# A change to a kernel

A Trainium2 kernel in raw Bass. Each change is traced through the code before it is run; then its result is given, and at the end why.

## The inputs

From the reference program:

~~~python
D_MODEL = 1024
BATCH = 1
SEQ = 512
DEPTH = 1
FOURIER_GROUPS = 4
FOURIER_WIDTH = D_MODEL // 2
FOURIER_GROUP_DIM = FOURIER_WIDTH // FOURIER_GROUPS
MLA_HEADS = 8
QK_NOPE_DIM = 64
QK_ROPE_DIM = 32
V_HEAD_DIM = (D_MODEL // 2) // MLA_HEADS
Q_LORA_RANK = 384
KV_LORA_RANK = 256
Q_BLOCK = 128
ROPE_THETA = 10000.0
D_FF = 2816
NORM_EPS = 1e-6
N_ADA = 9
W_IN_COLS = FOURIER_WIDTH + Q_LORA_RANK + KV_LORA_RANK + QK_ROPE_DIM + 2 * D_MODEL
SPLIT_1 = FOURIER_WIDTH
SPLIT_2 = SPLIT_1 + Q_LORA_RANK
SPLIT_3 = SPLIT_2 + KV_LORA_RANK
SPLIT_4 = SPLIT_3 + QK_ROPE_DIM
HEAD_DIM = 64
NSA_HEADS = 8
NSA_KV = 2
DSA_HEADS = 8
IDX_HEADS = 4
IDX_DIM = 64
CMP_LEN = 32
CMP_STRIDE = 16
CMP_HIDDEN = 2 * HEAD_DIM
SLC_LEN = 64
SLC_TOPN = 16
WIN = 512
DSA_TOPK = 256
D_FF_2 = 4 * D_MODEL
D_MIX = (NSA_HEADS + DSA_HEADS) * HEAD_DIM
EPS = 1e-6
SLC_Q_BLOCK = 16
NEG = -1e30
NSA_COLS = [NSA_HEADS * HEAD_DIM] + [NSA_KV * HEAD_DIM] * 6 + [NSA_HEADS * 3]
D_IN = sum(IN_COLS)
def setup_inputs(seed=0):
    out = dict(first_inputs(seed))
    for name, value in second_inputs(seed + 1).items():
        if name != "x":
            out[name + "_2"] = value
    return out
def setup_inputs(seed=0):
    import zlib
    import numpy as np
    out = dict(_drawn_inputs(seed))
    spreads = {}
    factors = {'ada_b': 4.127,
     'ffn1_norm': 8.0,
     'mix_norm': 8.0,
     'q_norm': 8.0,
     'w_q_up': 8.0,
     'kv_norm': 8.0,
     'w_kv_up': 4.817,
     'w_mla_out': 4.517,
     'ffn2_norm': 8.0,
     'b_ada_2': 3.469,
     'g_pre_mix_2': 4.467,
     'g_post_mix_2': 8.0,
     'g_pre_ffn_2': 8.0,
     'g_post_ffn_2': 8.0,
     'cmp_pe_k_2': 8.0,
     'cmp_pe_v_2': 56.514,
     'cmp_w1_k_2': 3.105,
     'cmp_w2_k_2': 3.165}
    for name, (base, spread) in spreads.items():
        noise = np.random.default_rng([zlib.crc32(name.encode()), seed]).standard_normal(out[name].shape)
        drawn = base * np.exp(spread * noise) if base else spread * noise
        out[name] = __import__('jax').numpy.asarray(drawn.astype(out[name].dtype))
    for name, factor in factors.items():
        out[name] = (out[name] * factor).astype(out[name].dtype)
    return out
~~~

## The kernel

This version passes the check below. Parts that the changes do not touch are left out, as marked.

~~~python
from contextlib import ExitStack
import numpy as np
import concourse.bass as bass
from concourse import mybir
F32 = mybir.dt.float32
F32R = mybir.dt.float32r
I32 = mybir.dt.int32
ALU = mybir.AluOpType
ACT = mybir.ActivationFunctionType
AX = mybir.AxisListType.X
P = 128
D = 1024
T = 512
NC = D // P
NQ = T // P
D_FF = 2816
D_FF_2 = 4096
FOURIER, Q_RANK, KV_RANK, ROPE_1 = 512, 384, 256, 32
MLA_HEADS, NOPE, V_DIM = 8, 64, 64
QK = NOPE + ROPE_1
NSA_HEADS, NSA_KV, HD = 8, 2, 64
IDX_HEADS = 4
CMP_LEN, CMP_STRIDE = 32, 16
N_CMP = (T - CMP_LEN) // CMP_STRIDE + 1
TOPK = min(256, T // 4)
NEG = -1e30
TAKEN = -3e38
EPS = 1e-6
START = 3
SLOT = 2048
N_VEC = 16
IN_Q = FOURIER
IN_KV = IN_Q + Q_RANK
IN_KR = IN_KV + KV_RANK
IN_GATE = IN_KR + ROPE_1
I2 = dict(qn=0, kc=512, vc=640, ks=768, vs=896, kw=1024, vw=1152, gl=1280, qd=1304, kd=1816, vd=1880,
          qi=1944, ki=2200, wi=2264)
ITERS = (6, 5)
FFN_TILES = 2 * sum(ITERS) + 16
W_FFN1 = 0
W_MIX = W_FFN1 + FFN_TILES
W_DFT_D = W_MIX + 5
W_DFT_S = W_DFT_D + 1
W_FO = W_DFT_S + 2
W_QUP = W_FO + 2
W_KVUP = W_QUP + 2
W_GATE = W_KVUP + 1
W_MLA = W_GATE + 8
W_OUT = W_MLA + 2
W_FFN2 = W_OUT + 4
W_IN2 = W_FFN2 + FFN_TILES
W_CMP = W_IN2 + 10
W_OUT2 = W_CMP + 4
W_FFN3 = W_OUT2 + 4
N_TILES = W_FFN3 + 32
ADA_1 = 9 * D // 256
ADA_STEPS = ADA_1 + 6 * D // 256
ADA_STEPS_1 = 38
START_STEPS = (0, 4, 1, 5, 2, 6, 3, 7)
ADA_START = len(START_STEPS)
ROWS = ADA_START // 2
K_ID, K_R64, K_R96, K_CAUSAL, K_CADD, K_CMUL, K_FREQ = 0, 128, 256, 352, 864, 992, 1120
K_COLS = 1122
V_FFN1, V_MIX, V_FFN2, V_FINAL, V_QN, V_KVN, V_ADA1 = 0, 8, 16, 24, 32, 35, 37
V_ADA2, V_PREMIX, V_POSTMIX, V_PREFFN, V_POSTFFN = 128, 176, 184, 192, 200
V_PE = 256
A_FFN1, A_MIX, A_FFN2, A_PREMIX, A_POSTMIX, A_PREFFN, A_POSTFFN, A_G1, A_G3 = range(0, 72, 8)
X_INIT, X_F1A, X_F1B, X_MIX, X_F2A, X_F2B, X_FINAL, X_ATT, X_END = range(0, 72, 8)
def constants():
# ... lines 70 to 86 left out
    k[NOPE:QK, K_FREQ] = np.tile(f1.astype(np.float32), 2)
    f2 = (10000.0 ** (-np.arange(32) / 32)).astype(np.float32)
    k[:, K_FREQ + 1] = np.tile(f2, 4)
# ... lines 90 to 95 left out
def build(nc, a, out):
# ... lines 97 to 99 left out
    def place(name, shape, dt=F32, at=None):
        n = 4 * int(np.prod(shape[1:]))
        if at is None:
            at = used[0]
            used[0] += -(-n // 32) * 32
        return nc.alloc_sbuf_tensor_at(name, shape, dt, offset=at)
    def sem(name):
        return ctx.enter_context(nc.semaphore(name))
    raw = place("raw", [P, 2, SLOT])
    w_hi = place("w_hi", [P, 2, SLOT], F32R)
    w_lo = place("w_lo", [P, 2, SLOT], F32R)
    xT = place("xT", [P, NC, T])
    h_hi = place("h_hi", [P, NC, T], F32R)
    h_lo = place("h_lo", [P, NC, T], F32R)
# ... lines 114 to 128 left out
    KB = 1024
    def at(kb):
        assert arena + kb * KB <= end, kb
        return int(arena + kb * KB)
# ... lines 133 to 147 left out
    u_hi = place("u_hi", [P, 4, T], F32R, at=at(46))
    u_lo = place("u_lo", [P, 4, T], F32R, at=at(54))
# ... lines 150 to 198 left out
    ps = ctx.enter_context(nc.psum_tensor("ps", [P, 8, 512], F32))
# ... lines 200 to 205 left out
    split_done = sem("split_done")
# ... lines 207 to 221 left out
    win_mm, win_hi, win_free = sem("win_mm"), sem("win_hi"), sem("win_free")
# ... lines 223 to 227 left out
    gate_mm, gate_done, yb_mm, yb_read, yb_sum, yb_hi, yb_lo = (
        sem(s) for s in ("gate_mm", "gate_done", "yb_mm", "yb_read", "yb_sum", "yb_hi", "yb_lo"))
    wo_mm = sem("wo_mm")
# ... lines 231 to 240 left out
    DIRECT = (4, 6)
    def added(i, m):
        return 8 * i + m + 1 - sum(d < i for d in DIRECT)
    def last_added(i):
        return added(i, 6 if i in DIRECT else 7)
    block = ctx.enter_context(nc.Block())
    def start_ada(q):
        return ada_more[:, q - 2] if 2 <= q < 7 else ada[:, q % 2]
    def w2d(w):
        return w.rearrange("o (k p) m -> p (o k) m", p=P)
# ... lines 251 to 253 left out
        def whole(src):
            return [(src, 0, src.shape[2], 0)], src.shape[1], src.shape[2]
# ... lines 256 to 269 left out
        def parts(*names):
            loads, c = [], 0
            for name, n in names:
                first = I2[name] if isinstance(name, str) else I2[name[0]] + name[1]
                loads.append((w_in2[:, :, first:first + n], c, n, 0))
                c += n
            return loads, NC, c
# ... lines 277 to 295 left out
    for n in range(N_TILES):
        loads_before[n % 2] += len(plan[n][0]) if n in plan else 1
        arrived[n] = 16 * loads_before[n % 2]
    def slot(t, n, kc, cols):
        return t[:, n % 2, 0:kc * cols].rearrange("p (k c) -> p k c", c=cols)
    def ffn_tiles(i):
        w = (W_FFN1, W_FFN2)[i]
        gate_w, up_w, down_w = (w2d(a[f"ffn{i + 1}_w_{s}"]) for s in ("gate", "up", "down"))
        halves, it0 = [], 0
        for iters in ITERS:
            halves.append((w, it0, iters))
            w += 2 * iters + 8
            it0 += iters
        return halves, gate_w, up_w, down_w
    def signal(ins, s, i, per, tiles=1):
        ins.then_inc(tile_used, tiles) if i % per == per - 1 else ins.then_inc(s, 1)
    def wait_product(eng, s, i, per, n0, tiles=1, before=0):
        if i % per == per - 1:
            eng.wait_ge(tile_used, n0 + (i // per + 1) * tiles)
        else:
            eng.wait_ge(s, before + i // per * (per - 1) + i % per + 1)
    ROT2 = [(W_IN2 + j, c) for j in (0, 1, 4, 5) for c in (0, 1)] + [(W_IN2 + 6, 0)]
    ROT2 += [(W_IN2 + j, c) for j in (7, 8, 9) for c in (0, 1)]
    def wait_rot2(eng, i):
        if ROT2[i][1]:
            eng.wait_ge(tile_used, ROT2[i][0] + 1)
        else:
            eng.wait_ge(rp_mm, 6 + sum(1 - last for _, last in ROT2[:i + 1]))
    @block.sync
    def _(sp):
        sp.dma_start(kst[:, 0:P], a["kst"][:, 0:P]).then_inc(id_in, 16)
        x_rows = a["x"].rearrange("o (c p) d -> p (o c) d", p=P)
        for j in range(4):
            c = slice(2 * P * j, 2 * P * j + 2 * P)
            sp.dma_start(x_nat[:, :, c], x_rows[:, :, c]).then_inc(x_in[j], 16)
        def ada_rows(s):
            w, c = (a["ada_w"], 256 * s) if s < ADA_1 else (a["w_ada_2"], 256 * (s - ADA_1))
            return w.rearrange("o (p j) n -> p (o j) n", j=NC), c
        def load_ada(s):
            w, c = ada_rows(s)
            if s == ADA_START:
                sp.wait_ge(row_summed, 1)
            else:
                sp.wait_ge(ada_summed, s - 1 - ROWS)
            sp.dma_start(ada[:, s % 2], w[:, :, c:c + 256]).then_inc(ada_in[s % 2], 16)
        def load_tile(n):
            loads, kc, cols = plan[n]
            sp.wait_ge(split_done, n - 1)
            for src, c0, m, p0 in loads:
                sp.dma_start(slot(raw, n, kc, cols)[p0:p0 + src.shape[0], :, c0:c0 + m], src).then_inc(raw_in[n % 2], 16)
        def load_gu(n0, i, w, it0, u, first=False):
            if not first:
                sp.wait_ge(split_done, n0 + 2 * i + u - 1)
            src = w[:, :, bass.ds((i + it0) * 256, 256)]
            sp.dma_start(slot(raw, n0 + u, NC, 256), src).then_inc(raw_in[(n0 + u) % 2], 16)
        def load_down(n0, w, k0, kc, j, u):
            n = n0 + 2 * j + u
            sp.wait_ge(split_done, n - 1)
            sp.dma_start(slot(raw, n, kc, 256), w[:, k0 + u * kc:k0 + u * kc + kc, 256 * j:256 * j + 256]).then_inc(raw_in[n % 2], 16)
        for i in range(2):
            halves, gate_w, up_w, down_w = ffn_tiles(i)
            for half, (n0, it0, iters) in enumerate(halves):
                i0 = 0
                s0 = (ADA_START, ADA_START + 16, 38, 50)[2 * i + half]
                if n0 == 0:
                    sp.wait_ge(c_in, 32)
                    sp.wait_ge(vec_in, 16 * N_VEC)
                    for q, s in enumerate(START_STEPS):
# ... lines 364 to 367 left out
                        if q in (1, 5):
                            load_gu(0, 0, (gate_w, up_w)[q == 5], 0, int(q == 5), first=True)
                    sp.dma_start(kst[:, P:K_COLS], a["kst"][:, P:K_COLS]).then_inc(kst_in, 16)
                    load_ada(s0)
# ... lines 372 to 382 left out
                for j in range(4):
                    for u in range(2):
                        load_down(n0 + 2 * iters, down_w, 2 * it0, kc, j, u)
                    if i == 0 and j % 2 == 0:
                        for u in range(2):
                            load_ada(s0 + 2 * iters + j + u)
# ... lines 389 to 391 left out
            else:
                for n in range(W_IN2, W_FFN3):
                    load_tile(n)
                    if n == W_CMP:
                        for j, name in enumerate(("cmp_w2_k_2", "cmp_w2_k_2", "cmp_w2_v_2")):
                            sp.wait_ge(split_done, n)
                            sp.dma_start(w2sb[:, j, :], a[name].rearrange("o p d -> p (o d)")).then_inc(w2_in, 16)
        up_w, down_w = w2d(a["w_up_2"]), w2d(a["w_down_2"])
        for half in range(2):
            n0 = W_FFN3 + 16 * half
            with sp.Fori(0, 4) as it:
                for u in range(2):
                    sp.wait_ge(split_done, it * 2 + (n0 + u - 1))
                    src = up_w[:, :, bass.ds(it * 512 + (2048 * half + 256 * u), 256)]
                    sp.dma_start(slot(raw, n0 + u, NC, 256), src).then_inc(raw_in[(n0 + u) % 2], 16)
            for j in range(4):
                for u in range(2):
# ... lines 409 to 415 left out
    def _(pool):
        def split(n, kc, cols, i=0, per=0, first=False, rows=P):
            size = kc * cols
            src, hi, lo = (t[0:rows, n % 2, 0:size] for t in (raw, w_hi, w_lo))
            pool.wait_ge(raw_in[n % 2], i * (8 * per) + arrived[n])
            if not first:
                pool.wait_ge(tile_used, i * per + (n - 1))
            pool.tensor_tensor(hi[:, 0:8], src[:, 0:8], ones[:, 0:8], ALU.mult)
# ... lines 424 to 427 left out
            for q in range(4):
                c = slice(q * quarter, q * quarter + quarter)
                last = pool.tensor_tensor(lo[:, c], src[:, c], hi[:, c].bitcast(F32), ALU.subtract)
            last.then_inc(split_done, 1)
        def split_down(n0, kc):
            with pool.Fori(0, 4) as j:
                for u in range(2):
                    split(n0 + u, kc, 256, j, 2)
        for i in range(2):
            for n0, it0, iters in ffn_tiles(i)[0]:
                if n0 == 0:
                    pool.wait_ge(set_up, 1)
                    split(0, NC, 256, first=True)
                    split(1, NC, 256, first=True)
                with pool.Fori(1 if n0 == 0 else 0, iters) as it:
                    for u in range(2):
# ... lines 444 to 453 left out
    def mla_units():
        return [dict(q=(lambda h, qc: q_all[:, h, P * qc:P * qc + P]), k=(lambda h, n: k_all[:, h, 0:n]), h=h,
                     width=lambda qc: T, mask=None, gate=None, scale=QK ** -0.5,
                     v=(lambda h, c: v_all[:, c, P * (h // 2):P * (h // 2) + P]), at=V_DIM * (h % 2), col=V_DIM * h,
                     added=0, last=True) for h in range(MLA_HEADS)]
    def half_of(t, h, c=None):
        r = HD * (h % 2)
        return t[r:r + HD] if c is None else t[r:r + HD, c]
    def causal_mask(qc):
        return kst[:, K_CAUSAL + T - P * (qc + 1):K_CAUSAL + T]
    SCORE_AT = [None, 0, 256, 640]
    def dsa_mask(qc):
        return causal_mask(0) if qc == 0 else score[:, SCORE_AT[qc]:SCORE_AT[qc] + P * (qc + 1)]
# ... lines 467 to 485 left out
    ATT = [dict(units=mla_units(), t0=0, u0=0, c0=0, o=o_nat1, p=p1, small=small1),
           dict(units=block2_units(), t0=4 * MLA_HEADS, u0=MLA_HEADS, c0=4, o=o_nat2, p=p2, small=small2)]
    B_S, B_T, B_O, B_PAIR = (0, 1, 2), (3, 5), (6, 7), 4
    pt = sq
    def finished_pair(att, u):
        if 0 <= u < len(att["units"]):
            x = att["units"][u]
            if x["last"] and x["h"] % 2 == 1:
                return pairs_done(att["units"], u) - 1
        return None
    def pairs_done(units, u):
        return sum(x["last"] and x["h"] % 2 == 1 for x in units[:u + 1])
    @block.tensor
    def _(pe):
        def mm3(o, wh, wl, xh, xl, start, stop):
            pe.matmul(o, wh, xh, start=start, stop=False)
            pe.matmul(o, wh, xl, start=False, stop=False)
            return pe.matmul(o, wl, xh, start=False, stop=stop)
        def group(o, n, kc, cols, c0, m, xh, xl, k0=0, start=True, stop=True):
            wh, wl = slot(w_hi, n, kc, cols), slot(w_lo, n, kc, cols)
            for k in range(kc):
                last = mm3(o, wh[:, k, c0:c0 + m], wl[:, k, c0:c0 + m], xh[:, k0 + k], xl[:, k0 + k],
                           start and k == 0, stop and k == kc - 1)
            return last
        def pair_of_groups(banks, n, h_ready, first_done=None):
            wh, wl = slot(w_hi, n, NC, 256), slot(w_lo, n, NC, 256)
            for k in range(NC):
                pe.wait_ge(h_lo_done, h_ready + k + 1)
                for m in range(2):
                    c = slice(P * m, P * m + P)
                    last = mm3(ps[:, banks[m]], wh[:, k, c], wl[:, k, c], h_hi[:, k], h_lo[:, k], k == 0, k == NC - 1)
                    if first_done is not None and k == NC - 1 and m == 0:
                        last.then_inc(first_done, 1)
            return last
        def norm_sum(i):
            if i:
                pe.wait_ge(n_std, i)
            if i in DIRECT:
                for m in range(NC):
                    pe.wait_ge(n_sq, 8 * i + m + 1)
                    last = pe.matmul(ps[:, B_NORM], ones[:], sq[:, m % 2], start=m == 0, stop=m == NC - 1)
                    last.then_inc(n_acc if m < NC - 1 else n_sum, 1)
                return
            pe.wait_ge(n_acc, added(i, 7))
            pe.matmul(ps[:, B_NORM], ones[:], sq_sum[:], start=True, stop=True).then_inc(n_sum, 1)
        def ada_mm_step(s, i=0, per=0, col=None):
            pe.wait_ge(ada_summed, i * per + (s + 1 - ROWS))
            for half in range(2):
                c = 2 * s + half
                o = ps[:, B_ADA, c:c + 1] if per == 0 else ps[:, B_ADA, bass.ds(i * (2 * per) + c, 1)]
                last = pe.matmul(o, ada_sum[:, s % 2, P * half:P * half + P], ones[:, 0:1], start=True, stop=True)
            last.then_inc(ada_mm, 1)
# ... lines 538 to 553 left out
        def start_row(pair):
            if pair == 0:
                pe.wait_ge(c_ready, 1)
            else:
                pe.wait_ge(row_ready, pair)
            pe.wait_ge(start_in[2 * pair], 16)
            for j in range(NC):
                last = pe.matmul(ps[0:1, 7, 0:256], cT[:, 0, j:j + 1], start_ada(2 * pair)[:, j], start=j == 0, stop=j == NC - 1)
            last.then_inc(row_summed, 1)
        def start_columns(pair):
            if pair:
                pe.wait_ge(mod_read, pair)
            for q, ready in ((0, row_ready), (1, ada_summed)):
                pe.wait_ge(ready, pair + 1)
                rows = slice(0, (1, P)[q])
                for half in range(2):
                    c = 2 * START_STEPS[2 * pair + q] + half
                    last = pe.matmul(ps[:, B_ADA, c:c + 1], ada_sum[rows, q, P * half:P * half + P], ones[rows, 0:1],
                                     start=True, stop=True)
                last.then_inc(ada_mm, 1)
        def first_gates(pair):
            wh, wl = slot(w_hi, 0, NC, 256), slot(w_lo, 0, NC, 256)
            pe.wait_ge(split_done, 1)
            for k in (2 * pair, 2 * pair + 1):
                pe.wait_ge(h_lo_done, k + 1)
                for m in range(2):
                    c = slice(P * m, P * m + P)
                    last = mm3(ps[:, m], wh[:, k, c], wl[:, k, c], h_hi[:, k], h_lo[:, k], k == 0, k == NC - 1)
            return last
        for pair in range(4):
# ... lines 584 to 592 left out
        def gate_up(i, half, it, tiles=(0, 1)):
# ... lines 594 to 597 left out
            for u in tiles:
                pe.wait_ge(split_done, it * 2 + (n0 + u + 1))
                pe.wait_ge((f["silu"], f["hid"])[u], it * 2 + (2 * it0 + START))
                if half:
# ... lines 602 to 605 left out
        def run_ffn(i):
            f = ffn[i]
            halves = ffn_tiles(i)[0]
            for half, (n0, it0, iters) in enumerate(halves):
                s0 = (ADA_START, ADA_START + 16, 38, 50)[2 * i + half]
                x0 = ((X_F1A, X_F1B), (X_F2A, X_F2B))[i][half]
                pe.wait_ge(mod_read, (4, 5, 7, 7)[2 * i + half])
                first = i == 0 and half == 0
                if first:
                    gate_up(0, 0, 0, tiles=(1,))
                with pe.Fori(int(first), iters) as it:
                    gate_up(i, half, it)
                pe.wait_ge(f["silu"], 2 * (it0 + iters) + START)
                n1 = n0 + 2 * iters
                with pe.Fori(0, 2) as jj:
                    for jo in range(2):
                        pe.wait_ge(x_ready, jj * 4 + (x0 + 2 * jo - 2))
                        for u in range(2):
                            n = n1 + 2 * jo + u
                            pe.wait_ge(split_done, jj * 4 + (n + 1))
                            pe.wait_ge(f["hid"], 2 * it0 + iters * (u + 1) + START)
                            for m in range(2):
                                last = group(ps[:, 2 * jo + m], n, iters, 256, P * m, P, g_hi, g_lo,
                                             k0=iters * u, start=u == 0, stop=u == 1)
                            last.then_inc(tile_used, 1)
                    if i == 0:
                        pe.wait_ge(mod_read, 5)
                        for u in range(2):
                            ada_mm_step(s0 + 2 * iters + u, jj, 2)
        run_ffn(0)
        norm_sum(1)
        def win_group(g, n, kc, cols, c0, m, xh, xl):
            if g >= 4:
                pe.wait_ge(win_free, g - 3)
            return group(ps[0:m, g % 4], n, kc, cols, c0, m, xh, xl)
        g = 0
        for j, outs in enumerate((((0, P), (P, P)), ((0, P), (P, P)), ((0, P), (64, QK)), ((0, P), (P, P)), ((0, P), (P, P)))):
            n = W_MIX + j
            pe.wait_ge(split_done, n + 1)
            if j == 0:
                signal(pair_of_groups((0, 1), n, 8, win_mm), win_mm, 1, 2)
                g = 2
                continue
            for c0, m in outs:
                last = win_group(g, n, NC, plan[n][2], c0, m, h_hi, h_lo)
                signal(last, win_mm, g, 2)
                g += 1
        for i, (b, s) in enumerate(((B_NORM, sq_sum), (B_NORM2, sq_sum2))):
            pe.wait_ge(l_acc, (3, 5)[i])
            pe.matmul(ps[:, b], ones[:], s[:], start=True, stop=True).then_inc(l_sum, 1)
        n = W_DFT_D
        pe.wait_ge(split_done, n + 1)
        ch, cl = slot(w_hi, n, 1, 256)[:, 0], slot(w_lo, n, 1, 256)[:, 0]
        for gr in range(4):
            for sp2 in range(2):
                pe.wait_ge(win_free, g - 3)
                if sp2 == 0:
                    pe.wait_ge(win_free, 7 + gr)
                for c in range(2):
                    s = slice(P * (2 * sp2 + c), P * (2 * sp2 + c) + P)
                    last = mm3(ps[:, g % 4, 256 * c:256 * c + 256], u_hi[:, gr, s], u_lo[:, gr, s], ch, cl, True, True)
                signal(last, win_mm, g - 10, 8)
                g += 1
        pe.wait_ge(win_free, 18)
        for j in range(2):
            pe.wait_ge(split_done, W_DFT_S + j + 1)
            th, tl = slot(w_hi, W_DFT_S + j, 4, T), slot(w_lo, W_DFT_S + j, 4, T)
            for gr in range(4):
                for c in range(NQ):
                    lo = (a_lo_0, a_lo_1)[c // 2][:, c % 2, gr, P * j:P * j + P]
                    last = mm3(ps[:, (g + gr) % 4], a_hi[:, c, gr, P * j:P * j + P], lo, th[:, c], tl[:, c],
                               j == 0 and c == 0, j == 1 and c == NQ - 1)
                if j == 1:
                    signal(last, win_mm, gr, 4)
                elif gr == 3:
                    last.then_inc(tile_used, 1)
        g += 4
        for j in range(2):
            n = W_FO + j
            pe.wait_ge(split_done, n + 1)
            for m in range(4):
                pe.wait_ge(win_free, max(g - 3, 22))
                signal(group(ps[:, g % 4], n, 4, 512, P * m, P, u_hi, u_lo), win_mm, m, 4)
                g += 1
        pe.wait_ge(win_free, 30)
        pe.wait_ge(l_lo_done, 5)
        def rot(r, lhs, rows, src):
            pe.wait_ge(rp_raw, r + 1)
            if r >= 2:
                pe.wait_ge(rp_out, r - 1)
            pe.matmul(ps[0:rows, 2 + r % 2], lhs, src[0:rows, r % 2], start=True, stop=True).then_inc(rp_rot, 1)
        pe.wait_ge(kst_in, 16)
        R96 = kst[0:QK, K_R96:K_R96 + QK]
        for r in range(10):
            if 1 <= r <= 8:
                h = r - 1
                if h % 4 == 0:
                    pe.wait_ge(split_done, W_QUP + h // 4 + 1)
                if r >= 3:
                    pe.wait_ge(rp_raw, r - 1)
                signal(group(ps[0:QK, r % 2], W_QUP + h // 4, 3, 4 * QK, QK * (h % 4), QK, ln_hi, ln_lo), rp_mm, h, 4)
            if r >= 1:
                rot(r - 1, R96, QK, rp_raw1)
        n = W_KVUP
        pe.wait_ge(split_done, n + 1)
        pe.wait_ge(l_std, 2)
        for h in range(MLA_HEADS):
            if h >= 3:
                pe.wait_ge(kv_ev, h - 2)
            group(ps[0:NOPE, 5 + h % 3], n, 2, 1024, P * h, NOPE, ln_hi, ln_lo, k0=3).then_inc(kv_mm, 1)
        vh, vl = (slot(t, n, 2, 1024).rearrange("p k (h c) -> p k h c", c=P) for t in (w_hi, w_lo))
        for c in range(NQ):
            i = MLA_HEADS + c
            pe.wait_ge(kv_ev, i - 2)
            for k in range(2):
                s = slice(P * c, P * c + P)
                last = mm3(ps[:, 5 + i % 3], ln_hi[:, 3 + k, s], ln_lo[:, 3 + k, s],
                           vh[:, k, :, NOPE:P], vl[:, k, :, NOPE:P], k == 0, k == 1)
            signal(last, kv_mm, i, MLA_HEADS + NQ)
        def attention(att):
            units, t0, u0 = att["units"], att["t0"], att["u0"]
            steps = 4 * len(units)
            def scores(t):
                x, qc = units[t // 4], t % 4
                if t >= 3:
                    pe.wait_ge(at_exp, t0 + t - 2)
                w = x["width"](qc)
                pe.matmul(ps[:, B_S[t % 3], 0:w], x["q"](x["h"], qc), x["k"](x["h"], w),
                          start=True, stop=True).then_inc(at_s, 1)
            def transposes(t):
                x, qc = units[t // 4], t % 4
                pe.wait_ge(at_exp, t0 + t + 1)
                if t >= 2:
                    pe.wait_ge(at_ev, t0 + t - 1)
                for c in range(x["width"](qc) // P):
                    last = pe.transpose(ps[:, B_T[t % 2], P * c:P * c + P],
                                        att["p"][:, t % 3, P * c:P * c + P], ident)
                last.then_inc(at_tr, 1)
            def values(t):
                u, qc = t // 4, t % 4
                x = units[u]
                pe.wait_ge(at_ev, t0 + t + 1)
                if qc == 0 and u >= 2:
                    pe.wait_ge(at_o, u0 + u - 1)
                n = x["width"](qc) // P
                for c in range(n):
                    last = pe.matmul(ps[:, B_O[u % 2], P * qc:P * qc + P], pt[:, t % 2, P * c:P * c + P],
                                     x["v"](x["h"], c), start=c == 0, stop=c == n - 1)
                last.then_inc(at_pv, 1)
            def turn_pair(u):
                pair = finished_pair(att, u)
                if pair is None:
                    return
                x = units[u]
                if x["added"]:
                    pe.wait_ge(at_sum, x["added"])
                else:
                    pe.wait_ge(at_o, u0 + u + 1)
                if pair:
                    pe.wait_ge(o_lo_done, att["c0"] + pair)
                for qc in range(NQ):
                    last = pe.transpose(ps[:, B_PAIR, P * qc:P * qc + P],
                                        att["o"][:, qc, x["col"] - HD:x["col"] + HD], ident)
                last.then_inc(at_pt, 1)
            for t in range(steps + 7):
                if t < steps:
                    scores(t)
                if 2 <= t < steps + 2:
                    transposes(t - 2)
                if 4 <= t < steps + 4:
                    values(t - 4)
                if t % 4 == 2:
                    turn_pair(t // 4 - 2)
        pe.wait_ge(rp_out, 9)
        pe.wait_ge(kv_ev, MLA_HEADS + NQ)
        pe.wait_ge(kr_copied, 8)
        attention(ATT[0])
        for i in range(16):
            n = W_GATE + i // 2
            if i % 2 == 0:
                pe.wait_ge(split_done, n + 1)
            if i >= 4:
                pe.wait_ge(gate_done, i - 3)
            last = group(ps[:, i % 4], n, NC, 256, P * (i % 2), P, h_hi, h_lo)
            signal(last, gate_mm, i, 2)
        pe.wait_ge(o_lo_done, 4)
        for i in range(8):
            n = W_MLA + i // 4
            if i % 4 == 0:
                pe.wait_ge(split_done, n + 1)
            pe.wait_ge(gate_done, 13 + i) if i < 4 else pe.wait_ge(yb_read, i - 3)
            signal(group(ps[:, i % 4], n, 4, 512, P * (i % 4), P, o_hi, o_lo), yb_mm, i, 4)
        pe.wait_ge(yb_lo, 8)
        for i in range(8):
            n = W_OUT + i // 2
            if i % 2 == 0:
                pe.wait_ge(split_done, n + 1)
            pe.wait_ge(yb_read, 5 + i) if i < 4 else pe.wait_ge(x_ready, X_MIX + i - 3)
            signal(group(ps[:, i % 4], n, NC, 256, P * (i % 2), P, h_hi, h_lo), wo_mm, i, 2)
        norm_sum(2)
        run_ffn(1)
        norm_sum(3)
        norm_sum(4)
        R64 = kst[:, K_R64:K_R64 + P]
        pend = [None]
        r = [0]
        def flush():
            if pend[0] is not None:
                rot(9 + pend[0], R64, P, rp_raw2)
                pend[0] = None
        def proj(n, half):
            i = 9 + r[0]
            pe.wait_ge(rp_raw, i - 1)
            signal(group(ps[:, i % 2], n, NC, 256, P * half, P, h_hi, h_lo), rp_mm, half, 2)
            flush()
            pend[0] = r[0]
            r[0] += 1
        def next_tile(n):
            pe.wait_ge(split_done, n + 1)
        n = W_IN2
        next_tile(n)
        pe.wait_ge(rp_raw, 9)
        signal(pair_of_groups((1, 0), n, 24, rp_mm), rp_mm, 1, 2)
        rot(9, R64, P, rp_raw2)
        pend[0], r[0] = 1, 2
        n = W_IN2 + 1
        next_tile(n)
        for c in range(2):
            proj(n, c)
        flush()
        next_tile(W_IN2 + 3)
        for c in range(NQ):
            s = slice(P * c, P * c + P)
            for j, (cols, c0) in enumerate(((256, 0), (92, 256))):
                th, tl = slot(w_hi, W_IN2 + 2 + j, NC, cols), slot(w_lo, W_IN2 + 2 + j, NC, cols)
                if j == 0 and c >= 2:
                    pe.wait_ge(nat_ev, c - 1)
                for k in range(NC):
                    last = mm3(ps[:, 6 + c % 2, c0:c0 + cols], h_hi[:, k, s], h_lo[:, k, s], th[:, k], tl[:, k],
                               k == 0, k == NC - 1)
            signal(last, nat_mm, c, NQ, tiles=2)
        pe.wait_ge(rp_out, 9 + 4)
        pe.wait_ge(nat_ev, 4)
# ... lines 849 to 863 left out
        pe.wait_ge(ix_relu, 11)
        group(ps[:, 6], n, NC, 256, P, P, h_hi, h_lo).then_inc(tile_used, 1)
        for j in range(3):
            next_tile(W_IN2 + 7 + j)
# ... lines 868 to 870 left out
        for j in range(2):
            pe.wait_ge(blk_lo_done, j + 1)
            pe.wait_ge(vc_ev, 1)
            for u in range(2):
                n = W_CMP + 2 * j + u
                next_tile(n)
                wh, wl = slot(w_hi, n, 16, P), slot(w_lo, n, 16, P)
                for l in range(16):
                    bh, bl = (t[:, 16 * u + l].rearrange("p g n -> p (g n)") for t in (blk_hi, blk_lo))
                    last = mm3(ps[0:2 * 32, (5, 7)[j], 0:P], bh, bl, wh[:, l], wl[:, l],
                               u == 0 and l == 0, u == 1 and l == 15)
                last.then_inc(tile_used, 1)
        for j in range(2):
# ... lines 884 to 888 left out
        for gr in range(2):
# ... lines 890 to 921 left out
        for i in range(8):
# ... lines 923 to 925 left out
            if i >= 4:
                pe.wait_ge(y_ready, i - 3)
            signal(group(ps[:, i % 4], n, NC, 256, P * (i % 2), P, h_hi, h_lo), wo2_mm, i, 2)
        norm_sum(5)
        norm_sum(6)
        for half in range(2):
            n0 = W_FFN3 + 16 * half
            with pe.Fori(0, 4) as it:
                for u in range(2):
                    pe.wait_ge(split_done, it * 2 + (n0 + u + 1))
                    pe.wait_ge(f3["relu"], it * 4 + (16 * half - 2 + 2 * u + START))
                    if half:
# ... lines 938 to 941 left out
            with pe.Fori(0, 2) as jj:
                for jo in range(2):
                    pe.wait_ge(y_ready, jj * 4 + (8 * half + 8 + 2 * jo - 2))
                    for u in range(2):
                        n = n1 + 2 * jo + u
                        pe.wait_ge(split_done, jj * 4 + (n + 1))
                        pe.wait_ge(f3["hid"], 16 * half + 8 * (u + 1) + START)
                        for m in range(2):
                            last = group(ps[:, 2 * jo + m], n, NC, 256, P * m, P, g_hi, g_lo,
                                         k0=8 * u, start=u == 0, stop=u == 1)
                        last.then_inc(tile_used, 1)
        norm_sum(7)
        for m in range(NC):
# ... lines 955 to 959 left out
            last.then_inc(out_tr, 1)
    def norm_squares(act, i, ready, first, src):
        for m in range(NC):
            act.wait_ge(ready, first + m + 1)
            if m >= 2:
                act.wait_ge(n_acc, added(i, m - 2))
            elif i:
                act.wait_ge(n_acc, last_added(i - 1))
            act.activation(sq[:, m % 2], src[:, m], ACT.Square).then_inc(n_sq, 1)
    def norm_root(act, i):
        act.wait_ge(n_sum, i + 1)
        if i:
            act.wait_ge(n_rb, i)
        act.activation(std[:], ps[:, B_NORM], ACT.Sqrt, scale=1.0 / D, bias=eps[:, 0:1]).then_inc(n_std, 1)
    def mod_high(act, i, shift, chunks=range(NC)):
        for m in chunks:
            act.wait_ge(h_t, 8 * i + m + 1)
            act.activation(h_hi[:, m], tt[:, m % 2], ACT.Identity, bias=mod[:, shift + m:shift + m + 1]).then_inc(h_hi_done, 1)
    @block.scalar
    def _(act):
        def rows(v, lo, n, r, c=0):
            src = v.rearrange("o (m p) -> (o m) p", p=P) if len(v.shape) == 2 else v.rearrange("(m p) -> m p", p=P)
            act.dma_start(vnat[r:r + n, c, :], src[lo:lo + n]).then_inc(vec_in, 16)
# ... lines 983 to 1005 left out
        def run_ffn(i):
            f = ffn[i]
            for half, (n0, it0, iters) in enumerate(ffn_tiles(i)[0]):
                with act.Fori(0, iters) as it:
                    for m in range(2):
                        act.wait_ge(tile_used, it * 2 + (n0 + 1))
                        act.wait_ge(f["hid"], it * 2 + (2 * it0 + START))
                        act.activation(sg[:, m], ps[:, m], ACT.Silu).then_inc(f["silu"], 1)
            norm_squares(act, (1, 3)[i], x_ready, (X_F1B, X_F2B)[i], xT)
# ... lines 1015 to 1017 left out
        for j in range(5):
            act.wait_ge(win_free, j + 1)
            act.wait_ge(l_acc, j - 1) if j >= 2 else act.wait_ge(n_acc, 16)
            act.activation(sq[:, j % 2], lat[:, j], ACT.Square).then_inc(l_sq, 1)
        for j in range(4):
            wait_product(act, win_mm, 6 + j, 2, W_MIX)
            act.copy(u_hi[:, j], ps[:, (6 + j) % 4]).then_inc(win_hi, 1)
        for j in range(8):
            g = 10 + j
            wait_product(act, win_mm, j, 8, W_DFT_D, before=5)
            act.copy(a_hi[:, 2 * (j % 2):2 * (j % 2) + 2, j // 2, :],
                     ps[:, g % 4].rearrange("p (c m) -> p c m", c=2)).then_inc(win_hi, 1)
# ... lines 1030 to 1038 left out
        for j in range(4):
            g = 18 + j
            wait_product(act, win_mm, j, 4, W_DFT_S, tiles=2, before=12)
            act.copy(u_hi[:, j], ps[:, g % 4]).then_inc(win_hi, 1)
        def sines(tab, src):
            b = src
            act.wait_ge(ang, 2 * b + 1)
            act.activation(tab[:, 0], tt[:, 0], ACT.Sin, scale=0.5).then_inc(sin_done, 1)
            act.wait_ge(ang, 2 * b + 2)
            act.activation(tab[:, 1], tt[:, 1], ACT.Sin, scale=-0.5, bias=eps[:, 1:2]).then_inc(sin_done, 1)
        sines(tab1, 0)
        for r in range(9):
            if r >= 2:
                act.wait_ge(rp_out, r - 1)
            if r == 0:
                act.wait_ge(win_free, 30)
                act.copy(rp_raw1[0:QK, 0], kr_raw[:]).then_inc(rp_raw, 1)
            else:
# ... lines 1057 to 1064 left out
        def attention(att, oh):
            units, t0, u0, p, small = (att[k] for k in ("units", "t0", "u0", "p", "small"))
            steps = 4 * len(units)
            def exps(t):
                x, qc = units[t // 4], t % 4
                w = x["width"](qc)
                act.wait_ge(at_nm, t0 + t + 1)
                if t >= 3:
                    act.wait_ge(at_tr, t0 + t - 2)
                src = ps[:, B_S[t % 3], 0:w] if x["mask"] is None else p[:, t % 3, 0:w]
                if qc == 0 and t >= 16:
                    act.wait_ge(at_o, u0 + t // 4 - 3)
                act.activation(p[:, t % 3, 0:w], src, ACT.Exp, bias=small[:, 8 + t % 8:9 + t % 8], scale=x["scale"],
                               accum_out=small[:, 16 + t % 16:17 + t % 16]).then_inc(at_exp, 1)
            def turn(t):
                x, qc = units[t // 4], t % 4
                w = x["width"](qc)
                act.wait_ge(at_tr, t0 + t + 1)
                if t >= 2:
                    act.wait_ge(at_pv, t0 + t - 1)
                act.copy(pt[:, t % 2, 0:w], ps[:, B_T[t % 2], 0:w]).then_inc(at_ev, 1)
            def out_high(u):
                pair = finished_pair(att, u)
                if pair is not None:
                    act.wait_ge(at_pt, att["c0"] + pair + 1)
                    act.copy(oh[:, pair], ps[:, B_PAIR]).then_inc(o_hi_done, 1)
# ... lines 1091 to 1102 left out
        for i in range(8):
            act.wait_ge(yb_sum, i + 1)
            act.copy(h_hi[:, i], tt[:, i % 2]).then_inc(yb_hi, 1)
        norm_squares(act, 2, x_ready, X_MIX, xT)
        norm_root(act, 2)
# ... lines 1108 to 1115 left out
        def raw_copy(i):
            wait_rot2(act, i)
            act.wait_ge(rp_out, 9 + i - 1)
            act.copy(rp_raw2[:, (9 + i) % 2], ps[:, (9 + i) % 2]).then_inc(rp_raw, 1)
# ... lines 1120 to 1179 left out
    def _(dve):
        count = [0]
        def step(ins):
            count[0] = count[0] + 1
            ins.then_inc(dve_step, 1)
            dve.wait_ge(dve_step, count[0])
        def column(t, c):
            return t[:, c:c + 1]
# ... lines 1188 to 1192 left out
        def norm_add(i, m):
            dve.wait_ge(n_sq, 8 * i + m + 1)
            if m == 0:
                if i:
                    dve.wait_ge(n_sum, i)
                    dve.wait_ge(n_acc, last_added(i - 1))
                dve.tensor_copy(sq_sum[:], sq[:, 0]).then_inc(n_acc, 1)
            else:
                dve.wait_ge(n_acc, added(i, m - 1))
                dve.tensor_tensor(sq_sum[:], sq_sum[:], sq[:, m % 2], ALU.add).then_inc(n_acc, 1)
        def norm_inverse(i):
            dve.wait_ge(n_std, i + 1)
            dve.reciprocal(rb[:], std[:]).then_inc(n_rb, 1)
            dve.wait_ge(n_rb, i + 1)
        def chunks_then_add(i, chunk):
            for m in range(NC + 1):
                if m < NC:
                    chunk(m)
                if m >= 1 and i not in DIRECT:
                    norm_add(i, m - 1)
# ... lines 1213 to 1225 left out
        def weighted_sum(dst, w, c):
            step(dve.tensor_scalar(dst, w[:, 0], cT[:, c, 0:1], None, ALU.mult))
            for j in range(1, NC):
                ins = dve.scalar_tensor_tensor(dst, w[:, j], cT[:, c, j:j + 1], dst, ALU.mult, ALU.add)
                if j < NC - 1:
                    step(ins)
            ins.then_inc(ada_summed, 1)
        def ada_step(s, i=0, per=0):
            b = s % 2
            dve.wait_ge(ada_in[b], i * (8 * per) + 16 * ((s - ADA_START) // 2 + 1))
            dve.wait_ge(ada_mm, i * per + (s - 1))
            weighted_sum(ada_sum[:, b], ada[:, b], 0 if s < ADA_1 else 1)
        def copy_x(m):
            dve.wait_ge(x_tr, m + 1)
            dve.tensor_copy(xT[:, m], ps[:, m % 4]).then_inc(x_ready, 1)
# ... lines 1241 to 1246 left out
        def read_mod(lo, hi, bias, steps_done):
            dve.wait_ge(ada_mm, steps_done)
            dve.tensor_tensor(mod[:, lo:hi], ps[:, B_ADA, lo:hi], vec[:, bias:bias + hi - lo], ALU.add).then_inc(mod_read, 1)
            reads[0] += 1
            dve.wait_ge(mod_read, reads[0])
        reads = [0]
        def gained(dst, scale_at, gain):
            step(dve.scalar_tensor_tensor(fac[:, dst:dst + 8], mod[:, scale_at:scale_at + 8], 1.0, vec[:, gain:gain + 8],
                                          ALU.add, ALU.mult))
# ... lines 1256 to 1274 left out
        def add_product(bank, m, factor):
            dve.scalar_tensor_tensor(xT[:, m], ps[:, bank], column(fac, factor + m), xT[:, m],
                                     ALU.mult, ALU.add).then_inc(x_ready, 1)
# ... lines 1278 to 1302 left out
                def down(m):
                    if i == 0 and m % 4 == 0:
                        for u in range(2):
                            ada_step(s0 + 2 * iters + m // 2 + u)
                    dve.wait_ge(tile_used, n1 + 2 * (m // 2) + 2)
                    add_product(m % 4, m, (A_G1, A_G3)[i])
# ... lines 1309 to 1322 left out
        for j in range(5):
            wait_product(dve, win_mm, j, 2, W_MIX)
            dve.tensor_copy(lat[:, j], ps[:, j % 4]).then_inc(win_free, 1)
        wait_product(dve, win_mm, 5, 2, W_MIX)
        dve.tensor_copy(kr_raw[:], ps[0:QK, 1]).then_inc(win_free, 1)
        for j in range(5):
            dve.wait_ge(l_sq, j + 1)
# ... lines 1330 to 1336 left out
        for j in range(4):
            dve.wait_ge(win_hi, j + 1)
            dve.tensor_tensor(u_lo[:, j], ps[:, (6 + j) % 4], u_hi[:, j].bitcast(F32), ALU.subtract).then_inc(win_free, 1)
        for j in range(8):
            g = 10 + j
            dve.wait_ge(win_hi, 4 + j + 1)
            sp2, gr = j % 2, j // 2
            dve.tensor_tensor((a_lo_0, a_lo_1)[sp2][:, :, gr, :], ps[:, g % 4].rearrange("p (c m) -> p c m", c=2),
                              a_hi[:, 2 * sp2:2 * sp2 + 2, gr, :].bitcast(F32), ALU.subtract).then_inc(win_free, 1)
        for i, dst in enumerate((std, rb)):
            dve.wait_ge(l_std, i + 1)
# ... lines 1348 to 1360 left out
        for j in range(4):
            dve.wait_ge(win_hi, 12 + j + 1)
            dve.tensor_tensor(u_lo[:, j], ps[:, (18 + j) % 4], u_hi[:, j].bitcast(F32), ALU.subtract).then_inc(win_free, 1)
        def angles(b, pos, tab):
            freq = column(kst, K_FREQ + b)
# ... lines 1366 to 1379 left out
            dve.wait_ge(ang, 2 * b + 1)
            dve.scalar_tensor_tensor(tt[:, 1], tt[:, 0], -1.0, tt[:, 0], ALU.mult, ALU.max).then_inc(ang, 1)
            dve.wait_ge(sin_done, 2 * b + 2)
            step(dve.scalar_tensor_tensor(tt[:, 0], tab[:, 0], 2.0, tab[:, 1], ALU.mult, ALU.mult))
# ... lines 1384 to 1387 left out
        for j in range(NC):
            wait_product(dve, win_mm, j, 4, W_FO, before=15)
            dve.tensor_copy(ya[:, j], ps[:, (22 + j) % 4]).then_inc(win_free, 1)
        def rotate(r, rows, src, tab, dst):
            dve.wait_ge(rp_raw, r + 1)
            dve.wait_ge(rp_out, r)
            step(dve.tensor_tensor(tt[0:rows, 0], src[0:rows, r % 2], tab[0:rows, 0], ALU.mult))
            dve.wait_ge(rp_rot, r + 1)
            step(dve.tensor_tensor(tt[0:rows, 1], ps[0:rows, 2 + r % 2], tab[0:rows, 1], ALU.mult))
            dve.tensor_tensor(dst, tt[0:rows, 0], tt[0:rows, 1], ALU.add).then_inc(rp_out, 1)
# ... lines 1398 to 1439 left out
            def out_low(u):
                pair = finished_pair(att, u)
                if pair is not None:
                    dve.wait_ge(o_hi_done, att["c0"] + pair + 1)
                    dve.tensor_tensor(ol[:, pair], ps[:, B_PAIR], oh[:, pair].bitcast(F32),
                                      ALU.subtract).then_inc(o_lo_done, 1)
# ... lines 1446 to 1460 left out
        for m in range(NC + 1):
            if m < NC:
                wait_product(dve, yb_mm, m, 4, W_MLA)
                dve.wait_ge(gate_done, 16)
                dve.tensor_tensor(gate[:, m], ps[:, m % 4], gate[:, 8 + m], ALU.mult).then_inc(yb_read, 1)
                dve.wait_ge(yb_read, m + 1)
                if m >= 2:
                    dve.wait_ge(yb_lo, m - 1)
                dve.tensor_tensor(tt[:, m % 2], gate[:, m], ya[:, m], ALU.add).then_inc(yb_sum, 1)
            if m >= 1:
                k = m - 1
                dve.wait_ge(yb_hi, k + 1)
                dve.wait_ge(yb_sum, k + 1)
                dve.tensor_tensor(h_lo[:, k], tt[:, k % 2], h_hi[:, k].bitcast(F32), ALU.subtract).then_inc(yb_lo, 1)
        def mix_out(m):
            wait_product(dve, wo_mm, m, 2, W_OUT)
            dve.scalar_tensor_tensor(xT[:, m], ps[:, m % 4], column(mod, 40 + m), xT[:, m],
                                     ALU.mult, ALU.add).then_inc(x_ready, 1)
# ... lines 1479 to 1488 left out
        def final_norm(m):
            dve.scalar_tensor_tensor(xT[:, m], xT[:, m], column(vec, V_FINAL + m), rb[:],
                                     ALU.mult, ALU.mult).then_inc(x_ready, 1)
# ... lines 1492 to 1496 left out
        def rotate2(i, dst):
            rotate(9 + i, P, rp_raw2, tab2, dst)
# ... lines 1499 to 1529 left out
        ROUNDS = TOPK // 8
        def select_round(i):
            qc, r = 1 + i // ROUNDS, i % ROUNDS
            s = score[:, SCORE_AT[qc]:SCORE_AT[qc] + P * (qc + 1)]
            step(dve.max(c8[:, 3, :], s))
            step(dve.match_replace(out=s, in_to_replace=c8[:, 3, :], in_values=s, imm_value=TAKEN))
            if r == ROUNDS - 1:
                step(dve.tensor_scalar(s, s, TAKEN / 2, NEG, ALU.is_gt, ALU.mult))
        step(dve.memset(v_diag[:], 0.0))
        selected = [0]
        def select(rounds):
            for _ in range(min(rounds, 3 * ROUNDS - selected[0])):
                select_round(selected[0])
                selected[0] += 1
# ... lines 1544 to 1551 left out
        def blocks(j):
            src = (kc, vc)[j]
            if j:
                dve.wait_ge(vc_ev, 1)
            dve.wait_ge(rp_out, 9 + 9)
            v = src[:].rearrange("p (a b) -> p b a", b=CMP_STRIDE)
            for c in range(2):
                pe_col = vec[:, V_PE + 32 * j + 16 * c:V_PE + 32 * j + 16 * c + 16].unsqueeze(2).broadcast_to([P, 16, 32])
                dve.tensor_tensor(tt[:, c].rearrange("p (l n) -> p l n", n=32), v[:, :, c:c + 32], pe_col,
                                  ALU.add).then_inc(blk_t, 1)
        def blocks_low(j):
            dve.wait_ge(blk_t, 2 * j + 2)
            dve.wait_ge(blk_hi_done, j + 1)
            for gr in range(2):
                rows = slice(HD * gr, HD * gr + HD)
                last = dve.tensor_tensor(blk_lo[rows, :, gr, :], tt[rows].rearrange("p a (l n) -> p (a l) n", n=32),
                                         blk_hi[rows, :, gr, :].bitcast(F32), ALU.subtract)
            last.then_inc(blk_lo_done, 1)
            dve.wait_ge(blk_lo_done, j + 1)
# ... lines 1571 to 1591 left out
        def per_head(col, qc):
            return c8[:, col, :].unsqueeze(2).broadcast_to([P, 8, 32])
        def mask8(first, qc):
            return kst[:, first + 32 * qc:first + 32 * qc + 32].unsqueeze(1).broadcast_to([P, 8, 32])
        def heads(t):
            return t.rearrange("p (h n) -> p h n", n=32)
        def cmp_scores(qc):
            s = heads(cs[:, qc % 2])
            dve.wait_ge(cm_s, qc + 1)
            if qc >= 2:
                dve.wait_ge(cm_tr, qc - 1)
            for gr in range(2):
                mask = kst[:, K_CADD + 32 * qc:K_CADD + 32 * qc + 32].unsqueeze(1).broadcast_to([P, 4, 32])
                ins = dve.tensor_tensor(s[:, 4 * gr:4 * gr + 4], heads(ps[:, 5 - qc % 2 + 2 * gr, 0:128]), mask, ALU.add)
            step(ins)
            step(dve.tensor_reduce(c8[:, 0, :], s, AX, ALU.max))
            dve.tensor_tensor(s, s, per_head(0, qc), ALU.subtract).then_inc(cm_sub, 1)
        def cmp_probs(qc):
            s = heads(cs[:, qc % 2])
            dve.wait_ge(cm_exp, qc + 1)
            step(dve.tensor_reduce(c8[:, 1, :], s, AX, ALU.add))
            step(dve.reciprocal(c8[:, 1, :], c8[:, 1, :]))
            g = gsig[:, qc, :].rearrange("p (h b) -> p h b", b=3)[:, :, 0]
            step(dve.tensor_tensor(c8[:, 2, :], c8[:, 1, :], g, ALU.mult))
            step(dve.tensor_tensor(s, s, mask8(K_CMUL, qc), ALU.mult))
            dve.tensor_tensor(s, s, per_head(2, qc), ALU.mult).then_inc(cm_p, 1)
# ... lines 1618 to 1625 left out
        def out2(m):
            wait_product(dve, wo2_mm, m, 2, W_OUT2)
            dve.tensor_copy(y2[:, m], ps[:, m % 4]).then_inc(y_ready, 1)
        def add_normed(factor, first):
            def chunk(m):
                if m:
                    dve.wait_ge(x_ready, first + m)
                step(dve.scalar_tensor_tensor(tt[:, m % 2], y2[:, m], column(fac, factor + m), rb[:], ALU.mult, ALU.mult))
                dve.tensor_tensor(xT[:, m], xT[:, m], tt[:, m % 2], ALU.add).then_inc(x_ready, 1)
            return chunk
# ... lines 1636 to 1657 left out
            def down(m):
                dve.wait_ge(tile_used, n1 + 2 * (m // 2) + 2)
                if half == 0:
                    dve.tensor_copy(y2[:, m], ps[:, m % 4]).then_inc(y_ready, 1)
                else:
                    dve.tensor_tensor(y2[:, m], y2[:, m], ps[:, m % 4], ALU.add).then_inc(y_ready, 1)
# ... lines 1664 to 1674 left out
def make(nc, arrays):
    handles = {name: nc.dram_tensor(f"in_{name}", list(v.shape), mybir.dt.from_np(v.dtype), kind="ExternalInput").ap()
               for name, v in arrays.items()}
    out = nc.dram_tensor("out_x", [1, T, D], F32, kind="ExternalOutput").ap()
    build(nc, handles, out)
def kernel(**inputs):
    import concourse.bacc as bacc
    from concourse.bass_utils import run_bass_kernel_spmd
    arrays = {name: np.ascontiguousarray(v) for name, v in inputs.items()}
    arrays["kst"], arrays["dft_d"], arrays["dft_s"] = constants()
    nc = bacc.Bacc("TRN2", target_bir_lowering=False, num_devices=1)
    make(nc, arrays)
    r = run_bass_kernel_spmd(nc, [{f"in_{name}": v for name, v in arrays.items()}], core_ids=[0])
    return r.results[0]["out_x"]
~~~

## The check

Each version is built for the chip and then run in the instruction-level simulator with its race detector on. The run must end, and the outputs must be finite and agree with the reference within bounds. A version can fail by a data race, a semaphore race, a deadlock, NaN or inf, wrong values, a read of memory that it has not written, or a refusal by the build. The simulator fills memory that was never written with NaN and refuses most reads of bytes that still belong to an earlier tile.

## Change 1, to the kernel above

~~~diff
--- before.py
+++ after.py
@@ -666,11 +666,12 @@
                     last = mm3(ps[:, g % 4, 256 * c:256 * c + 256], u_hi[:, gr, s], u_lo[:, gr, s], ch, cl, True, True)
                 signal(last, win_mm, g - 10, 8)
                 g += 1
-        pe.wait_ge(win_free, 18)
         for j in range(2):
             pe.wait_ge(split_done, W_DFT_S + j + 1)
             th, tl = slot(w_hi, W_DFT_S + j, 4, T), slot(w_lo, W_DFT_S + j, 4, T)
             for gr in range(4):
+                if j == 0:
+                    pe.wait_ge(win_free, 15 + gr)
                 for c in range(NQ):
                     lo = (a_lo_0, a_lo_1)[c // 2][:, c % 2, gr, P * j:P * j + P]
                     last = mm3(ps[:, (g + gr) % 4], a_hi[:, c, gr, P * j:P * j + P], lo, th[:, c], tl[:, c],
@@ -683,10 +684,19 @@
         for j in range(2):
             n = W_FO + j
             pe.wait_ge(split_done, n + 1)
-            for m in range(4):
-                pe.wait_ge(win_free, max(g - 3, 22))
-                signal(group(ps[:, g % 4], n, 4, 512, P * m, P, u_hi, u_lo), win_mm, m, 4)
-                g += 1
+            wh, wl = slot(w_hi, n, 4, 512), slot(w_lo, n, 4, 512)
+            for first in (0, 2):
+                if j or first:
+                    pe.wait_ge(win_free, g - 2)
+                for k in range(4):
+                    if j == 0 and first == 0:
+                        pe.wait_ge(win_free, 19 + k)
+                    for m in (first, first + 1):
+                        c = slice(P * m, P * m + P)
+                        last = mm3(ps[:, (g + m - first) % 4], wh[:, k, c], wl[:, k, c], u_hi[:, k], u_lo[:, k], k == 0, k == 3)
+                        if k == 3:
+                            signal(last, win_mm, m, 4)
+                g += 2
         pe.wait_ge(win_free, 30)
         pe.wait_ge(l_lo_done, 5)
         def rot(r, lhs, rows, src):
@@ -795,8 +805,17 @@
                 pe.wait_ge(split_done, n + 1)
             pe.wait_ge(gate_done, 13 + i) if i < 4 else pe.wait_ge(yb_read, i - 3)
             signal(group(ps[:, i % 4], n, 4, 512, P * (i % 4), P, o_hi, o_lo), yb_mm, i, 4)
-        pe.wait_ge(yb_lo, 8)
-        for i in range(8):
+        pe.wait_ge(split_done, W_OUT + 1)
+        pe.wait_ge(yb_read, 6)
+        wh, wl = slot(w_hi, W_OUT, NC, 256), slot(w_lo, W_OUT, NC, 256)
+        for k in range(NC):
+            pe.wait_ge(yb_lo, k + 1)
+            for i in range(2):
+                c = slice(P * i, P * i + P)
+                last = mm3(ps[:, i], wh[:, k, c], wl[:, k, c], h_hi[:, k], h_lo[:, k], k == 0, k == NC - 1)
+                if k == NC - 1:
+                    signal(last, wo_mm, i, 2)
+        for i in range(2, 8):
             n = W_OUT + i // 2
             if i % 2 == 0:
                 pe.wait_ge(split_done, n + 1)
~~~

### Trace

1. The diff, hunk by hunk.
   - Hunk A (DFT_S): `pe.wait_ge(win_free, 18)` goes. `pe.wait_ge(win_free, 15 + gr)` comes in while `j == 0`. It touches banks 0 to 3, `a_hi`, `a_lo_0/1` and `win_free`.
   - Hunk B (W_FO): eight `group` calls, each behind `max(g - 3, 22)`, become pairs of banks with k outside m. The new waits are `g - 2` and, for the first pair, `19 + k`. It touches banks 0 to 3, `u_hi`, `u_lo`, `win_mm` and `tile_used`.
   - Hunk C (W_OUT): `yb_lo >= 8` goes. The first two outputs run k by k behind `yb_lo >= k + 1`, after `split_done >= W_OUT + 1` and `yb_read >= 6`. It touches banks 0 and 1, `h_hi`, `h_lo` and `wo_mm`.

2. The increments of `win_free`, all on DVE in the printed code:
   - `lat` gives 1 to 5 and `kr_raw` gives 6.
   - The first `u_lo` loop gives 7 to 10.
   - The `a_lo` loop gives 11 to 18 (group g = 10 + j gives 11 + j).
   - The second `u_lo` loop gives 19 to 22 (g = 18 + j gives 19 + j).
   - `ya` gives 23 to 30.
   The constants 18, 22 and 30 of the passing code agree with this count, so the unseen DVE lines between these loops add nothing to it.

3. Hunk A, banks. g is 18, so gr = 0, 1, 2, 3 write banks 2, 3, 0, 1. Their last readers were groups g = 14, 15, 16, 17, whose DVE reads give 15, 16, 17, 18. DVE waits `win_hi` for the ACT copy before each subtract, so the ACT read of the bank is covered as well. `15 + gr` names exactly the right value for each bank.

4. Hunk A, data. Does `a_hi[:, c, gr]` exist for all four c? Group gr is written by j = 2gr and 2gr + 1, whose second increment gives 12 + 2gr: 12, 14, 16, 18. The waits are 15, 16, 17, 18, so each is enough. ACT and DVE may still write other gr planes while the PE reads plane gr, but `a_hi[:, 2 * (j % 2):..., j // 2, :]` and `a_lo_x[:, :, gr, :]` are different elements from plane gr. For `j == 1` every wait has already been passed, the last at 18. Hunk A closes.

5. Hunk B, the data side of the first pair. For j = 0, first = 0 the PE waits 19, 20, 21, 22 before k = 0, 1, 2, 3. `u_lo[:, k]` is written with increment 19 + k, after `dve.wait_ge(win_hi, 12 + j + 1)` covers the write of `u_hi[:, k]`. The operands are ready in time.

6. Hunk B, the bank side of the first pair. g is 22, and `ps[:, (g + m - first) % 4]` gives bank 2 for m = 0 and bank 3 for m = 1. Who last held these banks?
   - DFT_S wrote `ps[:, (g + gr) % 4]` with g = 18: gr = 0 in bank 2, gr = 1 in bank 3.
   - ACT reads them by `act.copy(u_hi[:, j], ps[:, g % 4])`, g = 18 + j.
   - DVE reads them by `dve.tensor_tensor(u_lo[:, j], ps[:, (18 + j) % 4], ...)`. Bank 2 is released at 19 and bank 3 at 20.
   At k = 0 the PE waits only for 19. It then issues three matmuls into bank 2 and three into bank 3, the first of those with `k == 0` as start. The wait for 20 comes only at k = 1. Is bank 3 free at that time?

7. Other waits that might order the DVE read of bank 3 before that write:
   - The branch `if j or first: pe.wait_ge(win_free, g - 2)` is skipped for j = 0, first = 0.
   - `pe.wait_ge(split_done, n + 1)` with n = W_FO depends on Pool. Pool's split waits `tile_used >= n - 1`, which is W_DFT_S + 1, an increment of the PE itself after the j = 0 half of DFT_S. It also waits on `raw_in`, from a load behind `split_done`. Neither passes through DVE or ACT at this stage.
   - `win_free >= 19` says that DVE's subtract for j = 0 is done. The subtract for j = 1 comes later on DVE, behind `win_hi >= 14`.
   - The removed `max(g - 3, 22)` for g = 22 and 23 was the wait that covered both banks.
   So nothing orders the PE's first write to bank 3 after DVE's read for `u_lo[:, 1]`. ACT's copy of bank 3 into `u_hi[:, 1]`, which gives win_hi = 14, is not ordered by 19 either: win_free = 19 needs only win_hi = 13.

8. What this does. The start matmul overwrites the 512 columns of bank 3 that DVE subtracts `u_hi[:, 1]` from. Both engines use all 128 partitions of the same bank. The Trainium skill's PSUM page says that two engines on one bank and quadrant at once raise a collision error, and that engines run in parallel unless a semaphore stands between them. Three bank-2 matmuls stand in front on the PE, but time spent there is no ordering. If the write lands first, `u_lo[:, 1]` would also be wrong.

9. Hunk B, later pairs.
   - g = 24 waits 22: banks 0 and 1, last read for g = 20 and 21, released at 21 and 22.
   - g = 26 waits 24: banks 2 and 3, released by `ya` reads at 23 and 24.
   - g = 28 waits 26: banks 0 and 1, released at 25 and 26.
   All are covered. `signal(last, win_mm, m, 4)` fires in order m = 0, 1, 2, with `tile_used` at m = 3, so `wait_product(dve, win_mm, j, 4, W_FO, before=15)` still counts correctly. No cycle forms either: DVE's 20 depends only on DFT_S results already issued.

10. Hunk C. Banks 0 and 1 last held i = 4 and 5 of `yb_mm`, read by DVE with `yb_read` 5 and 6, so the wait for 6 covers both at once. `h_lo[:, k]` gives `yb_lo` k + 1 after `yb_hi` k + 1, which covers `h_hi[:, k]`. ACT overwriting `h_hi` after `yb_sum` follows every gate matmul, since those precede `yb_mm` in PE order and the Trainium skill states that matmuls complete in program order. i = 2 and 3 keep `yb_read` 7 and 8. i = 0 signals `wo_mm`, i = 1 `tile_used`, as before. DVE runs the whole yb loop before `mix_out`, so the early start cannot block it. Hunk C closes.

11. Weighing. Hunks A and C are exact. Hunk B's first pair writes bank 3 behind win_free 19 where 20 is needed, with no other edge. The missing order exists on every schedule, so the race detector should report the PE write to bank 3 against the DVE or ACT read of it. Wrong `u_lo[:, 1]` values would be a consequence met later. The forecast is a data race at the start of W_FO.

Verdict before the run: it fails with a data race (chance of passing: 4 in 100).

### Result

The version failed with a data race.

~~~text
PsumBankConflict: PSUM bank conflict (core 0): PE WRITE(ps) and the earlier DVE READ(ps) both use PSUM bank 3, partitions 0-31, and nothing orders them: the earlier instruction is DVE instruction #477 and engine PE is only synchronized with DVE instructions through #476.
Prior Instruction I-10471 : DVE TensorTensor wait:S[win_hi]>=14 out=[dt.float32r@u_lo_84_set+512:[[2048, 128], [1, 512]]] in=[dt.float32@ps_set+1536:[[4096, 128], [1, 512]], dt.float32@u_hi_83_set+512:[[2048, 128], [1, 512]]] op=AluOpType.subtract  update:S[win_free]++1
Current Instruction I-2997 :  PE Matmult out=[dt.float32@ps_set+1536:[[4096, 128], [1, 512]]] in=[dt.float32r@u_hi_83_set:[[2048, 128], [1, 512]], dt.float32r@w_hi_50_set+128:[[4096, 128], [1, 128]]] start_tensor_calc=True stop_tensor_calc=False tile_size=(128, 128) tile_position=(0, 0) 
~~~

## Trying a fix

Steps 6 and 7 found this. The message's bank 3 write is the first m = 1 matmul of W_FO, issued behind `win_free` 19. DVE #477, behind `win_hi` 14, is the subtract into `u_lo[:, 1]` that releases bank 3 at 20; PE is synchronized only through #476.

~~~diff
--- before.py
+++ after.py
@@ -690,7 +690,7 @@
                     pe.wait_ge(win_free, g - 2)
                 for k in range(4):
-                    if j == 0 and first == 0:
-                        pe.wait_ge(win_free, 19 + k)
                     for m in (first, first + 1):
+                        if j == 0 and first == 0:
+                            pe.wait_ge(win_free, 19 + max(k, m))
                         c = slice(P * m, P * m + P)
                         last = mm3(ps[:, (g + m - first) % 4], wh[:, k, c], wl[:, k, c], u_hi[:, k], u_lo[:, k], k == 0, k == 3)
~~~

Bank 3 is now first written behind 20, which follows both ACT's copy and DVE's subtract of it; bank 2 still starts behind 19, and every k keeps its operand wait. No increment moves. DVE reaches 20 from DFT_S products already issued, so no cycle forms. Later pairs wait 22, 24 and 26, which match their banks. Hunks A and C recount cleanly; what remains is a fault hidden behind left-out lines. Chance of passing: 93 in 100.

The patched version passed the check.

The pass confirms that waiting for 20 before the first write to bank 3 removes the reported conflict; the patched version was not run on a chip. The patch cures the fault and gives up nothing of the change: bank 2 still starts behind 19, and no extra order comes in. The later pairs and hunks A and C passed only together with it, so no run proves them alone. The printed code shows no second place to mend.

## Why change 1 failed

The rule is that a matmul may write a PSUM bank only after a semaphore wait, or a draining barrier of both engines, that covers the last access by another engine to the same bank and quadrant, which the arrival of an operand chunk need not show. It comes from the PSUM page of the Trainium skill. Before the change, `max(g - 3, 22)` held both banks back. On a chip the result could be wrong: the page says that TensorE and VectorE on one bank and quadrant together raise `PSUM_COLLISION`.

The trace in hindsight. The forecast was right, and steps 6 and 7 decided it. Step 8 credits the PSUM page with the statement that engines run in parallel unless a semaphore stands between them; that statement stands on the architecture overview page, and the argument is unchanged. The message confirms the DVE read as the conflicting access. The ACT copy of bank 3 that step 7 also names is unordered by the printed lines too, but the message does not name it. The patched version keeps hunks A and C and the later pairs, and the simulator found no fault there, which agrees with steps 3, 4, 9 and 10.

To carry over. When a loop is turned so that one pass starts writing several PSUM banks, check that before the first write to each bank a wait covers the last access to it by another engine, and not only the arrival of the operand chunk that the pass reads.
